# A change to a kernel

A Trainium2 kernel in Tile for eight cores. Each change is traced through the code before it is run; then its result is given, and at the end why.

## The inputs

From the reference program:

~~~python
D_MODEL = 1024
BATCH = 1
SEQ = 512
DEPTH = 2
GRID_W = 64
CTX_LEN = 256
FOUR_GROUPS = 4
FOUR_GC = D_MODEL // 8
FOUR_WIDTH = FOUR_GROUPS * FOUR_GC
NA_HEADS = 8
NA_HEAD_DIM = D_MODEL // 16
NA_WIDTH = NA_HEADS * NA_HEAD_DIM
NA_WIN_ROWS = 8
NA_WIN_COLS = 16
POOL_SIZES = (2, 4, 8, 16)
POOL_GC = D_MODEL // len(POOL_SIZES)
MLP_HIDDEN = 4 * D_MODEL
N_MOD = 6
RMS_EPS = 1e-6
N_EVEN = (DEPTH + 1) // 2
N_ODD = DEPTH // 2
kernel_name = "hybrid_fnet_natten_pool_dit_block"
_drawn_inputs = setup_float32
def setup_float32(seed: int = 0) -> dict:
    key = jax.random.key(0)
    ks = jax.random.split(key, 20)
    f32 = jnp.float32
    n = lambda k, s: jax.random.normal(k, s, f32)
    return {
        "x": n(ks[0], (BATCH, SEQ, D_MODEL)),
        "c": n(ks[1], (BATCH, D_MODEL)),
        "ctx": n(ks[2], (BATCH, CTX_LEN, D_MODEL)),
        "c_ctx": n(ks[3], (D_MODEL,)),
        "w_mod": n(ks[4], (DEPTH, D_MODEL, N_MOD * D_MODEL)) * D_MODEL ** -0.5,
        "b_mod": n(ks[5], (DEPTH, N_MOD * D_MODEL)) * 0.02,
        "norm1_g": 1.0 + 0.02 * n(ks[6], (DEPTH, D_MODEL)),
        "norm2_g": 1.0 + 0.02 * n(ks[7], (DEPTH, D_MODEL)),
        "w_in_even": n(ks[8], (N_EVEN, D_MODEL, FOUR_WIDTH + 3 * NA_WIDTH)) * D_MODEL ** -0.5,
        "w_four": n(ks[9], (N_EVEN, FOUR_GROUPS, FOUR_GC, FOUR_GC)) * FOUR_GC ** -0.5,
        "q_norm_g": 1.0 + 0.02 * n(ks[10], (N_EVEN, NA_HEAD_DIM)),
        "k_norm_g": 1.0 + 0.02 * n(ks[11], (N_EVEN, NA_HEAD_DIM)),
        "rpb": 0.1 * n(ks[12], (N_EVEN, NA_HEADS, 2 * NA_WIN_ROWS - 1, 2 * NA_WIN_COLS - 1)),
        "w_out_even": n(ks[13], (N_EVEN, FOUR_WIDTH + NA_WIDTH, D_MODEL)) * (FOUR_WIDTH + NA_WIDTH) ** -0.5,
        "w_pool": n(ks[14], (N_ODD, len(POOL_SIZES), POOL_GC, POOL_GC)) * POOL_GC ** -0.5,
        "pool_scale": 1.0 + 0.1 * n(ks[15], (N_ODD, D_MODEL)),
        "w_mlp1": n(ks[16], (DEPTH, D_MODEL, MLP_HIDDEN)) * D_MODEL ** -0.5,
        "w_mlp2": n(ks[17], (DEPTH, MLP_HIDDEN, D_MODEL)) * MLP_HIDDEN ** -0.5,
    }
def setup_float32(seed=0):
    import zlib
    import numpy as np
    out = dict(_drawn_inputs(seed))
    spreads = {}
    factors = {'norm1_g': 6.137, 'norm2_g': 2.75, 'q_norm_g': 8.0, 'k_norm_g': 8.0, 'rpb': 8.0}
    for name, (base, spread) in spreads.items():
        noise = np.random.default_rng([zlib.crc32(name.encode()), seed]).standard_normal(out[name].shape)
        drawn = base * np.exp(spread * noise) if base else spread * noise
        out[name] = __import__('jax').numpy.asarray(drawn.astype(out[name].dtype))
    for name, factor in factors.items():
        out[name] = (out[name] * factor).astype(out[name].dtype)
    return out
def setup_inputs():
    return {k: jnp.asarray(v).astype(jnp.bfloat16) for k, v in setup_float32(0).items()}
~~~

## The kernel

This version passes the check below. Parts that the changes do not touch are left out, as marked.

~~~python
import math
import numpy as np
import ml_dtypes
import concourse.bass as bass
from concourse import mybir
BF = mybir.dt.bfloat16
F32 = mybir.dt.float32
FH = mybir.dt.float16
AF = mybir.ActivationFunctionType
ALU = mybir.AluOpType
AX = mybir.AxisListType
GROUPS = [list(range(8))]
# ... lines 13 to 28 left out
def _tables():
# ... lines 30 to 34 left out
    dft = np.stack([cn, sn], 0).reshape(2, 4, 128, 256).transpose(2, 1, 0, 3)
# ... lines 36 to 40 left out
    ident = np.eye(128)
# ... lines 42 to 49 left out
    for pid in range(8):
        for gi, w in enumerate((2, 4, 8, 16)):
            for t in range(64):
                tt = pid * 64 + t
                lo, hi = max(tt - w // 2, 0), min(tt + w - w // 2, 512)
                for m in range(lo, hi):
                    pm[pid, (m - pid * 64 + 8) if m - pid * 64 < 64 and m >= pid * 64 else (m - pid * 64 - 64) if m >= pid * 64 else (m - pid * 64 + 80), gi, t] += 1.0 / (hi - lo)
                pm[pid, t + 8, gi, t] -= 1.0
# ... lines 58 to 60 left out
    small = np.concatenate([ident, flip, sign, np.zeros((128, 7)), dftc.reshape(128, 256),
                            mask.reshape(128, 128)], 1)
    bf = ml_dtypes.bfloat16
    return (dft.reshape(128, 2048).astype(bf), small.astype(bf), pm.reshape(640, 256).astype(bf))
def kernel(tc, ins, outs):
# ... lines 66 to 68 left out
    with tc.sbuf_pool(name="sb", bufs=1) as sb, \
            tc.tile_pool(name="dr", bufs=1, space=bass.MemoryType.DRAM) as dr, \
            tc.psum_pool(name="ps", bufs=7) as pp, \
            tc.psum_pool(name="pw", bufs=1) as pw, \
            tc.manual_schedule(engines={ET.PE, ET.Activation, ET.DVE, ET.SP}):
        _body(tc, nc, ins, outs, tables, sb, dr, pp, pw)
def _body(tc, nc, ins, outs, tables, sb, dr, pp, pw):
    out = outs[0]
    dft_d = nc.inline_tensor(tables[0], name="dft_tab")
    small_d = nc.inline_tensor(tables[1], name="small_tab")
    pm_d = nc.inline_tensor(tables[2], name="pool_tab")
    V, A, PE, SP = nc.vector, nc.scalar, nc.tensor, nc.sync
    def T(name, shape, dt=BF, tag=None):
        return sb.tile(shape, dt, name=name, tag=tag or name)
    def PS(name, shape=(128, 512), dt=F32):
        return pp.tile(list(shape), dt, name=name, tag="ps")
    def gate(load, behind):
        tc.add_manual_dep(load.ins, behind.ins.name,
                          mybir.DependencyInfo(mybir.DependencyClass.Sync, mybir.DependencyReason.DATA), reason="load order")
    A.preload_act_table_set("natural_log_exp_and_others")
    pid = SP.partition_id()
    xe = T("xe", [96, 1024])
    cc2 = T("cc2", [128, 2])
    wm = [T("wm0", [128, 6144], tag="wm0"), T("wm1", [128, 5120], tag="wm1")]
    A.dma_start(out=wm[0][:, 0:1024], in_=ins["w_mod"][0, :, 0:1024])
    A.dma_start(out=cc2[:, 0:1], in_=ins["c"].rearrange("a p -> p a"))
    A.dma_start(out=cc2[:, 1:2], in_=ins["c_ctx"].rearrange("(p a) -> p a", a=1))
    A.dma_start(out=xe[64:96, :], in_=ins["ctx"][0])
    SP.dma_start(out=xe[0:64, :], in_=ins["x"][0, bass.ds(pid * 64, 64), :])
    small = T("small", [128, 528])
    SP.dma_start(out=small[:, 0:144], in_=small_d[:, 0:144])
    SP.dma_start(out=wm[0][:, 1024:2048], in_=ins["w_mod"][0, :, 1024:2048])
    rpv = T("rpv", [8, 248])
    rb = ins["rpb"][0, 0]
    nc.gpsimd.dma_start(out=rpv[:], in_=bass.AP(tensor=rb.tensor, offset=rb.offset, ap=[[31, 8], [1, 248]]))
    rows = T("rows", [96, 128])
    nc.gpsimd.dma_start(out=rows[:], in_=ins["b_mod"].rearrange("l (m p) -> (l m) p", p=128))
    gains = T("gains", [16, 128])
    nc.gpsimd.dma_start(out=gains[:], in_=ins["norm1_g"].rearrange("l (k p) -> (l k) p", p=128))
    qkg = T("qkg", [64, 2])
    nc.gpsimd.dma_start(out=qkg[:, 0:1], in_=ins["q_norm_g"].rearrange("a p -> p a"))
    nc.gpsimd.dma_start(out=qkg[:, 1:2], in_=ins["k_norm_g"].rearrange("a p -> p a"))
    win = ins["w_in_even"][0]
    w_x = T("w_x", [128, 8, 320])
    pid2 = SP.snap(pid // 2)
# ... lines 114 to 120 stand in the diff
    dftc = small[:, 144:400].rearrange("p (a b) -> p a b", a=2)
    maskc = small[:, 400:528].rearrange("p (b g i) -> p b g i", b=4, g=4)
    ones = T("ones", [128, 128])
# ... lines 124 to 131 stand in the diff
            PE.matmul(wps[:, 0:m], lhsT=src[:, 0:128], rhs=src, start=True, stop=True)
    sendO = T("sendO", [128, 8, 80])
    V.memset(sendO[:, 0, 72:80], 0.0)
    V.memset(sendO[:, 7, 0:8], 0.0)
    PIECES = ((0, 0, 4), (0, 4, 4), (1, 0, 2), (1, 2, 2), (1, 4, 2), (1, 6, 2))
    sendM = [T(f"sendM0_{q}", [128, 8, n, 40], tag=f"sendM{q}") for q, (_, _, n) in enumerate(PIECES)]
    for s_, (h, _, _) in zip(sendM, PIECES):
# ... lines 139 to 145 left out
    V.memset(blk[:], 0.0)
    V.memset(blk[0:64, 0:64], 1.0)
    V.memset(blk[64:128, 64:128], 1.0)
    identh = T("identh", [128, 128], FH)
    class Exchanges:
        def __init__(self, cc):
            self.cc, self.n = cc, 0
        def send(self, recv, dst, src, **pattern):
            sem = self.cc.sems[self.n]
            self.n += 1
            inc = self.cc.remote_dma_broadcast_einops(dst, src, remote_sem=sem, **pattern)
            return sem, inc, recv
        def gather(self, recv, dst, src):
            return self.send(recv, dst, src, repeat="R p f -> S p R f")
        def scatter(self, recv, dst, src):
            return self.send(recv, dst, src, rearrange="R p S f -> S p R f")
        def wait(self, sent):
            self.cc.wait_inc(sent[0], sent[1], acquire=[sent[2]])
# ... lines 164 to 170 stand in the diff
    A.activation(out=sg[:], in_=cc2[:], func=AF.Exp, scale=-1.0)
    V.tensor_scalar(out=sg[:], in0=sg[:], scalar1=1.0, scalar2=None, op0=ALU.add)
    V.reciprocal(out=sg[:], in_=sg[:])
    V.scalar_tensor_tensor(out=junk2[:], in0=xe[:, 512:1024], scalar=1.0, in1=xe[:, 512:1024], op0=ALU.mult,
                           op1=ALU.mult, accum_out=ssx[:, 1:2])
    V.tensor_tensor(out=sg[:], in0=sg[:], in1=cc2[:], op=ALU.mult)
    sc2 = T("sc2", [128, 4])
    V.tensor_copy(out=sc2[:, 0:2], in_=sg[:])
    V.tensor_tensor(out=sc2[:, 2:4], in0=sg[:], in1=sc2[:, 0:2], op=ALU.subtract)
    A.activation(out=junk[:], in_=xe[:, 0:512], func=AF.Square, accum_out=ssx[:, 0:1])
    V.tensor_tensor(out=rsx[:], in0=ssx[:, 0:1], in1=ssx[:, 1:2], op=ALU.add)
    A.activation(out=rsx[:], in_=rsx[:], func=AF.Ln, scale=1.0 / 1024, bias=1e-6)
    A.activation(out=rsx[:], in_=rsx[:], func=AF.Exp, scale=-0.5)
    V.tensor_copy(out=identh[:], in_=ident)
    warm(9)
    pflip = PS("pflip", [8, 248])
    PE.matmul(pflip[:], lhsT=flip, rhs=rpv[:], start=True, stop=True)
    A.activation(out=rpw[:].rearrange("r (d k) -> r d k", k=8)[:, 16:47, :],
                 in_=pflip[:].rearrange("r (k d) -> r d k", k=8), func=AF.Copy)
    psa = PS("psa", [128, 16, 4])
    for j in range(16):
        PE.matmul(psa[:, j, :], lhsT=wm[0][:, j * 128:(j + 1) * 128], rhs=sc2[:], start=True, stop=True)
    sendA = T("sendA", [128, 16, 2], F32)
    xn = T("xn", [96, 1024], FH)
    for q in range(2):
        V.tensor_scalar(out=xn[:, q * 512:(q + 1) * 512], in0=xe[:, q * 512:(q + 1) * 512], scalar1=rsx[:, 0:1],
                        scalar2=None, op0=ALU.mult)
    V.tensor_copy(out=sendA[:], in_=psa[:, :, 0:2])
    V.tensor_tensor(out=sendA[:], in0=sendA[:], in1=psa[:, :, 2:4], op=ALU.add)
    warm(1)
    recvA = T("recvA", [128, 8, 32], F32)
    recvX = [T(f"recvX{q}", [128, 8, 4, 64], FH) for q in range(2)]
    recvC = T("recvC", [128, 8, 8, 32], FH)
    with exchanges([recvA, recvX[0], recvX[1], recvC]) as cc:
        ex = Exchanges(cc)
        a = ex.gather(recvA[:], recvA[:], sendA[:].rearrange("p a b -> p (a b)"))
        pxn = [PS(f"pxn{q}", [128, 4, 96], FH) for q in range(2)]
        for k in range(8):
            PE.transpose(pxn[k // 4][:, k % 4, :], xn[:, k * 128:(k + 1) * 128], identh[0:96, 0:96])
        sendX = [T(f"sendX{q}", [128, 4, 64], FH) for q in range(2)]
        sendC = T("sendC", [128, 8, 32], FH)
        A.activation(out=sendX[0][:], in_=pxn[0][:, :, 0:64], func=AF.Copy)
        V.tensor_copy(out=sendX[1][:], in_=pxn[1][:, :, 0:64])
        A.activation(out=sendC[:, 0:4, :], in_=pxn[0][:, :, 64:96], func=AF.Copy)
        sent_x = V.tensor_copy(out=sendC[:, 4:8, :], in_=pxn[1][:, :, 64:96])
        xs = [ex.gather(d_[:], d_[:].rearrange("p r k t -> p r (k t)"), s_[:].rearrange("p k t -> p (k t)"))
              for d_, s_ in ((recvX[0], sendX[0]), (recvX[1], sendX[1]), (recvC, sendC))]
        for s_ in [a] + xs:
            ex.wait(s_)
    bcol = T("bcol", [128, 96], F32)
    pst = PS("pst", [128, 96], BF)
    PE.transpose(pst[:], rows[:], ident[0:96, 0:96])
    A.activation(out=bcol[:], in_=pst[:], func=AF.Copy)
    gcol = T("gcol", [128, 40], F32)
# ... lines 225 to 257 stand in the diff
    V.scalar_tensor_tensor(out=gsA[:], in0=mA[:, 8:16, :], scalar=1.0,
                           in1=gcol[:, 0:8].unsqueeze(2).to_broadcast([128, 8, 2]), op0=ALU.add, op1=ALU.mult)
# ... lines 260 to 279 stand in the diff
    bm = T("bm", [128, 4, 256])
    qT = T("qT", [64, 512], FH)
    kT = T("kT", [64, 512], FH)
    kcT = T("kcT", [64, 256], FH)
    qb = T("qb", [64, 512], F32)
    sqq = T("sqq", [128, 512])
    sqc = T("sqc", [64, 256])
    rqk = T("rqk", [128, 512], F32)
    rkc = T("rkc", [64, 256], F32)
# ... lines 289 to 316 stand in the diff
                        op1=ALU.mult)
    for b in range(4):
        nc.gpsimd.tensor_tensor(
# ... lines 320 to 372 stand in the diff
            for j in range(2):
                PE.transpose(pT[:, j, :], P[b][:, j * 128:(j + 1) * 128], ident)
        else:
            PE.transpose(pT[64:128, 0, :], P[b][:, 0:64], ident)
            PE.transpose(pT[0:64, 0, :], P[b][:, 192:256], ident)
            PE.transpose(pT[:, 1, :], P[b][:, 64:192], ident)
# ... lines 379 to 389 stand in the diff
            t0 = 0 if b == 0 else 2
            seq = [(v_all[:, t0, :], 0), (v_all[:, t0 + 1, :], 1)]
        else:
# ... lines 393 to 406 stand in the diff
        for j in range(n):
            PE.matmul(psb[:, j:j + 1], lhsT=wm[l][:, (c0 + j) * 128:(c0 + j + 1) * 128], rhs=sc2[:, 0:1],
                      start=True, stop=True)
        return A.activation(out=dst, in_=psb[:], func=AF.Copy)
    def mods_sum(recv, l, m0, n, name):
        mod = T(f"mod{name}", [128, n], F32)
        V.tensor_reduce(out=mod[:], in_=recv[:].rearrange("p r f -> p f r"), axis=AX.X, op=ALU.add)
        V.tensor_tensor(out=mod[:], in0=mod[:], in1=bcol[:, l * 48 + m0:l * 48 + m0 + n], op=ALU.add)
        return mod
    def gain(name, scale, g):
# ... lines 417 to 510 stand in the diff
    pm = T("pm", [80, 4, 64])
    def load_w1(l, h):
        src = ins["w_mlp1"][l].rearrange("(k p) f -> p k f", p=128)
        return SP.dma_start(out=w1[l][:, 4 * h:4 * h + 4], in_=src[:, 4 * h:4 * h + 4])
    def load_w2(l):
        src = ins["w_mlp2"][l].rearrange("(k p) f -> p k f", p=128)
        a = SP.dma_start(out=w2[l][:, :, 0:512], in_=src[:, :, 0:512])
        SP.dma_start(out=w2[l][:, :, 512:1024], in_=src[:, :, 512:1024])
# ... lines 519 to 526 stand in the diff
    pxe = PS("pxe", [128, 8, 80], BF)
    for k in range(8):
        PE.transpose(pxe[:, k, :], xr[:, k * 128:(k + 1) * 128], ident[0:80, 0:80])
    xeT = T("xeT", [128, 8, 80])
    A.activation(out=xeT[:], in_=pxe[:], func=AF.Copy)
    mod0 = mods_sum(recvB, 0, 16, 24, "B")
# ... lines 533 to 540 stand in the diff
            if eng is A:
                A.activation(out=dst[:, k, :], in_=w1[l][:, k, :], func=AF.Copy, scale=gs[:, k:k + 1])
            else:
                V.tensor_scalar(out=dst[:, k, :], in0=w1[l][:, k, :], scalar1=gs[:, k:k + 1], scalar2=None, op0=ALU.mult)
    h1 = T("h1", [128, 8, 80], F32)
    scale_w1(0, w1s_0, gs2_0, (0, 1, 2, 3), V)
    class Norm:
        def __init__(self, l, h, o):
            self.h = h[:, :, o:o + 64]
            self.sq = T(f"sq{l}", [128, 8, 64], tag="sq")
            self.pn = PS(f"pn{l}", [128, 64])
        def square(self, j, n=1):
            A.activation(out=self.sq[:, j:j + n, :], in_=self.h[:, j:j + n, :], func=AF.Square)
        def add(self, j):
            PE.matmul(self.pn[:], lhsT=ones, rhs=self.sq[:, j, :], start=j == 0, stop=j == 7)
    norm = Norm(0, h1, 8)
    for j in range(8):
        py = PS(f"py{j}", [128, 80])
        for r in range(8):
            PE.matmul(py[:], lhsT=w_o[:, r, j * 128:(j + 1) * 128], rhs=recvO[:, r, :], start=r == 0, stop=r == 7)
        V.scalar_tensor_tensor(out=h1[:, j, :], in0=py[:], scalar=gate1[:, j:j + 1], in1=xeT[:, j, :],
                               op0=ALU.mult, op1=ALU.add)
        norm.square(j)
        if j >= 2:
            norm.add(j - 2)
    norm.add(6)
    norm.add(7)
    SPLIT = ((0, 8), (8, 24), (32, 32))
    def shift(l, sh):
        shb = T(f"shb{l}", [128, 8])
        A.activation(out=shb[:], in_=sh, func=AF.Copy)
        return shb
    def hidden_bias(l, shb):
        pb = PS(f"pb{l}", [128, 4])
        for j in range(4):
            for k in range(8):
                PE.matmul(pb[:, j:j + 1], lhsT=w1[l][:, k, j * 128:(j + 1) * 128], rhs=shb[:, k:k + 1],
                          start=k == 0, stop=k == 7)
        b1 = T(f"b1_{l}", [128, 4], F32)
        A.activation(out=b1[:], in_=pb[:], func=AF.Copy)
        return b1
    def add_gated(dst, sums, gate, base, tmp):
        n, w = dst.shape[1], dst.shape[2]
        if n <= 2:
            for j in range(n):
                V.scalar_tensor_tensor(out=dst[:, j, :], in0=sums[:, j, :], scalar=gate[:, j:j + 1], in1=base[:, j, :],
                                       op0=ALU.mult, op1=ALU.add)
            return
        V.tensor_tensor(out=tmp, in0=sums, in1=gate.unsqueeze(2).to_broadcast([128, n, w]), op=ALU.mult)
        V.tensor_tensor(out=dst, in0=tmp, in1=base, op=ALU.add)
    class Mlp:
        def __init__(self, l, w, b1):
            self.l, self.w, self.b1 = l, w, b1
            self.W = 40 if l == 0 else 32
            self.a2 = [T(f"a2_{l}{h}", [128, 4, 8, 32], tag=f"a2_{h}") for h in range(2)]
            self.rl = T(f"rl{l}", [128, 4, 256], tag="rl")
            self.recvU = [T(f"recvU{l}{q}", [128, 8, 8, n], tag=f"recvU{q}") for q, (_, n) in enumerate(SPLIT)]
            self.recvM = [T(f"recvM{l}_{q}", [128, 8, n, self.W], tag=f"recvM{q}") for q, (_, _, n) in enumerate(PIECES)]
            self.sendM = sendM if l == 0 else [
                T(f"sendM1_{q}", [128, 8, n, 32], tag=f"sendM{q}") for q, (_, _, n) in enumerate(PIECES)]
            self.sums = T(f"sums{l}", [128, 4, self.W], F32, tag="sums")
        def front(self, norm, more=()):
            l = self.l
            rs = T(f"rs{l}", [128, 64], F32)
            A.activation(out=rs[:], in_=norm.pn[:], func=AF.Ln, scale=1.0 / 1024, bias=1e-6)
            A.activation(out=rs[:], in_=rs[:], func=AF.Exp, scale=-0.5)
            sendU = [T(f"sendU{l}{q}", [128, 8, n], tag=f"sendU{q}") for q, (_, n) in enumerate(SPLIT)]
            for q, (o, n) in enumerate(SPLIT):
                sent = V.tensor_tensor(out=sendU[q][:], in0=norm.h[:, :, o:o + n],
                                       in1=rs[:, o:o + n].unsqueeze(1).to_broadcast([128, 8, n]), op=ALU.mult)
            with exchanges(self.recvU + [r_ for r_, _ in more]) as cc:
                ex = Exchanges(cc)
                us = [ex.gather(r_[:], r_[:].rearrange("p r k t -> p r (k t)"), s_[:].rearrange("p k t -> p (k t)"))
                      for r_, s_ in zip(self.recvU, sendU)]
                us += [ex.gather(r_[:], r_[:], s_[:]) for r_, s_ in more]
                for u_ in us:
                    ex.wait(u_)
            self.last_u = sendU[2][:].rearrange("p k t -> p (k t)")
            return sent
        def up(self, q, js=range(4)):
            o, n = SPLIT[q]
            l, half, o = self.l, o // 32, o % 32
            for j in js:
                ph = PS(f"ph{l}_{q}{j}", [128, 8 * n])
                for k in range(8):
                    PE.matmul(ph[:], lhsT=self.w[:, k, j * 128:(j + 1) * 128], rhs=self.recvU[q][:, :, k, :],
                              start=k == 0, stop=k == 7)
                A.activation(out=self.rl[:, j, 0:8 * n], in_=ph[:], func=AF.Relu, bias=self.b1[:, j:j + 1])
                rv = self.rl[:, j, 0:8 * n].rearrange("p (r t) -> p r t", r=8)
                V.tensor_tensor(out=self.a2[half][:, j, :, o:o + n], in0=rv, in1=rv, op=ALU.mult)
        def mult(self, dst, half, j, k):
            PE.matmul(dst, lhsT=w2[self.l][:, k, j * 128:(j + 1) * 128],
                      rhs=self.a2[half][:, k].rearrange("p r t -> p (r t)"), start=k == 0, stop=k == 3)
        def keep(self, q, j, n, pm_, big, small):
            half, j0, _ = PIECES[q]
# ... lines 636 to 639 left out
            elif half == 0:
                done = big(s_[:, :, :, 8:40], pmv)
                small(s_[:, :, 0:7, 0:8], pmv[:, :, 1:8, 0:8])
                return done
            else:
                big(s_[:, :, :, 0:32], pmv)
                small(s_[:, :, 1:8, 32:40], pmv[:, :, 0:7, 24:32])
        def down(self, q, j, n=2, big=None, small=None):
            half = PIECES[q][0]
            pm_ = PS(f"pm{self.l}_{half}{j}", [128, n * 256])
            for i in range(n):
                for k in range(4):
                    self.mult(pm_[:, i * 256:(i + 1) * 256], half, j + i, k)
            return self.keep(q, j, n, pm_, big or act_copy, small or dve_copy)
        def down_first(self, q):
            half = PIECES[q][0]
            first = [PS(f"pm{self.l}_{half}{j}", [128, 256]) for j in (0, 1)]
            for j in (0, 1):
                for k in range(3):
                    self.mult(first[j][:], half, j, k)
            for j in (0, 1):
                self.mult(first[j][:], half, j, 3)
                self.keep(q, j, 1, first[j], act_copy, act_copy)
        def scatter(self, ex, q):
            r_, s_ = self.recvM[q], self.sendM[q]
            return ex.scatter(r_[:], r_[:].rearrange("p r k t -> p r (k t)"), s_[:].rearrange("p r k t -> p r (k t)"))
        def fold(self, q):
            n = PIECES[q][2]
            if q < 3:
                sums = self.sums[:, 0:n]
                V.tensor_reduce(out=sums.rearrange("p a b -> p (a b)"),
                                in_=self.recvM[q][:].rearrange("p r a b -> p (a b) r"), axis=AX.X, op=ALU.add)
                return sums
            psum = PS(f"psum{self.l}_{q}", [128, n, self.W])
            for r in range(8):
                PE.matmul(psum[:].rearrange("p a b -> p (a b)"), lhsT=ident,
                          rhs=self.recvM[q][:, r].rearrange("p a b -> p (a b)"), start=r == 0, stop=r == 7)
            return psum[:]
    def act_copy(o, i):
        return A.activation(out=o, in_=i, func=AF.Copy)
    def dve_copy(o, i):
        V.tensor_copy(out=o, in_=i)
    mlp = Mlp(0, w1s_0, None)
    shb = shift(0, sh2_0)
    recvS = T("recvS", [128, 8, 48], F32)
# ... lines 685 to 694 stand in the diff
    mlp.up(1, [0])
    modS = T("modS", [128, 48], F32)
    V.tensor_reduce(out=modS[:], in_=recvS[:].rearrange("p r f -> p f r"), axis=AX.X, op=ALU.add)
    V.tensor_tensor(out=modS[:, 0:8], in0=modS[:, 0:8], in1=bcol[:, 40:48], op=ALU.add)
    V.tensor_tensor(out=modS[:, 8:48], in0=modS[:, 8:48], in1=bcol[:, 56:96], op=ALU.add)
    gate2_0, gate2_1 = modS[:, 0:8], modS[:, 40:48]
    gs1b = gain("gs1b", modS[:, 8:16], gcol[:, 8:16])
    gp = T("gp", [128, 8], F32)
    V.tensor_tensor(out=gp[:], in0=modS[:, 16:24], in1=gcol[:, 32:40], op=ALU.mult)
# ... lines 704 to 706 left out
    SP.dma_start(out=scr2[:].rearrange("(j p) -> p j", p=128), in_=gp[:])
    gprow = T("gprow", [80, 4, 256], F32, tag="recvX1")
    SP.dma_start(out=gprow[:].rearrange("p a b -> p (a b)"),
                 in_=bass.AP(tensor=scr2[:].tensor, offset=scr2[:].offset, ap=[[0, 80], [1, 1024]]))
# ... lines 711 to 715 left out
    zs = T("zs", [80, 4, 256], tag="rqk")
    with exchanges(mlp.recvM) as cc:
# ... lines 718 to 722 left out
        ms.append(mlp.scatter(ex, 0))
# ... lines 724 to 726 left out
        gate(load_w2(1), mlp.down(1, 6))
        ms.append(mlp.scatter(ex, 1))
        def residual(q, sums=None):
            half, j0, n = PIECES[q]
            c, js = slice(half * 40, half * 40 + 40), slice(j0, j0 + n)
# ... lines 732 to 734 left out
            V.tensor_tensor(out=h2b[:, js, c], in0=hv, in1=gs1b[:, js].unsqueeze(2).to_broadcast([128, n, 40]), op=ALU.mult)
            if half:
                A.activation(out=sqp[:, js, c], in_=hv, func=AF.Square)
        pn = PS("pnp", [80, 1])
        pz = {}
        def pool_squares(j0, n):
            for j in range(j0, j0 + n):
                PE.matmul(pn[:], lhsT=sqp[:, j, :], rhs=ones[:, 0:1], start=j == 0, stop=j == 7)
        def pool_in(j0, n):
            pz[j0] = PS(f"pz{j0}", [80, n // 2, 256])
            for g in range(n // 2):
                for k in range(2):
                    kk = j0 + 2 * g + k
                    PE.matmul(pz[j0][:, g, :], lhsT=h2b[:, kk, :], rhs=w_p[:, kk, :], start=k == 0, stop=k == 1)
        def pool_out(j0, n):
            gs_ = slice(j0 // 2, (j0 + n) // 2)
            V.tensor_tensor(out=zs[:, gs_, :], in0=pz[j0][:], in1=gprow[:, gs_, :], op=ALU.mult)
# ... lines 752 to 772 left out
        A.activation(out=sqp[:, :, 0:40], in_=h2[:, :, 0:40], func=AF.Square)
# ... lines 774 to 787 left out
    A.activation(out=rsp[:], in_=pn[:], func=AF.Ln, scale=1.0 / 1024, bias=1e-6)
    A.activation(out=rsp[:], in_=rsp[:], func=AF.Exp, scale=-0.5)
    pms = T("pms", [80, 4, 64])
    V.tensor_scalar(out=pms[:], in0=pm[:], scalar1=rsp[:, 0:1], scalar2=None, op0=ALU.mult)
# ... lines 792 to 794 left out
    norm = Norm(1, h3, 0)
# ... lines 796 to 800 left out
        V.tensor_tensor(out=h3[:, 4 * q:4 * q + 4, :], in0=pyp[:], in1=h2[:, 4 * q:4 * q + 4, 8:72], op=ALU.add)
# ... lines 802 to 805 left out
    mlp = Mlp(1, w1s_1, b1_1)
# ... lines 807 to 812 left out
    OUTS = ((0, 0, 4), (0, 4, 4), (1, 0, 4), (1, 4, 2), (1, 6, 2))
# ... lines 814 to 818 left out
    with exchanges(mlp.recvM + every) as cc:
# ... lines 820 to 822 left out
        def close(q, sums=None):
            half, j0, n = PIECES[q]
# ... lines 825 to 827 left out
        def turn_back(q):
            half, j0, n = OUTS[q]
# ... lines 830 to 833 left out
        def deliver(q, pfin, copy):
            half, j0, n = OUTS[q]
# ... lines 836 to 874 left out
~~~

## The check

Each version is built for the chip and then run in the instruction-level simulator with its race detector on. The run must end, and the outputs must be finite and agree with the reference within bounds. A version can fail by a data race, a semaphore race, a deadlock, NaN or inf, wrong values, a read of memory that it has not written, or a refusal by the build. The simulator fills memory that was never written with NaN and refuses most reads of bytes that still belong to an earlier tile. Tile gives a tile its slot at its first write; tiles of one tag take their slots in the order in which the code first writes them, while other ready work may be reordered; a deadlock over slots is found when the kernel is built. The race detector takes semaphore waits and drains, with what follows from them, as order. Queue order serves between TensorE's matmuls and transposes, except in the row-tile case below; on another engine it does not order a compute instruction's write after an earlier compute instruction's read, whatever the distance. It also counts as data races, when nothing orders them, two engines on one PSUM bank and 32-partition quadrant, reads included; two matmuls from different row tiles of one tiling mode into one bank and quadrant; and two Pool instructions in which different Q7 cores both read or both write the same 16 partitions, the cores being counted from each operand's start partition. A wait on an engine's compute instruction covers its earlier compute instructions. Most reads of SBUF or PSUM bytes last written under another tensor's name are refused, padding included.

## Change 1, to the kernel above

~~~diff
--- before.py
+++ after.py
@@ -114,7 +114,10 @@
     for s in range(3):
         SP.dma_start(out=w_x[:, :, 128 + 64 * s:192 + 64 * s],
                      in_=win[:, bass.ds(pid * 64 + (512 + 512 * s), 64)].rearrange("(k p) f -> p k f", p=128))
-    SP.dma_start(out=w_x[:, :, 0:128], in_=win[:, bass.ds(pid2 * 128, 128)].rearrange("(k p) f -> p k f", p=128))
+    def load_f(h):
+        wf = win[:, bass.ds(pid2 * 128, 128)].rearrange("(k p) f -> p k f", p=128)
+        SP.dma_start(out=w_x[:, 4 * h:4 * h + 4, 0:128], in_=wf[:, 4 * h:4 * h + 4])
+    load_f(0)
     ident = small[:, 0:128]
     flip = small[0:8, 128:136]
     sign = small[:, 136:137]
@@ -124,8 +127,9 @@
     blk = T("blk", [128, 128])
     wsrc = T("wsrc", [128, 512])
     V.memset(wsrc[:], 0.0)
-    wps = pw.tile([128, 512], F32, name="wps", tag="wps")
+    wbank = [pw.tile([128, 512], F32, name="wps", tag="wps")]
     def warm(n, src=None):
+        wps = wbank[0]
         src = wsrc[:] if src is None else src
         m = src.shape[-1]
         for _ in range(n):
@@ -164,7 +168,7 @@
     def exchanges(recvs):
         return tc.collective(replica_groups=GROUPS, shared_outs=[r_[:] for r_ in recvs], sems=len(recvs))
     sg = T("sg", [128, 2], F32)
-    junk = T("junk", [96, 512])
+    junk = T("junk", [96, 512], tag="sqq")
     junk2 = T("junk2", [96, 512])
     ssx = T("ssx", [96, 2], F32)
     rsx = T("rsx", [96, 1], F32)
@@ -225,33 +229,44 @@
     pst1 = PS("pst1", [128, 16], BF)
     PE.transpose(pst1[:], gains[:], ident[0:16, 0:16])
     A.activation(out=gcol[:, 0:16], in_=pst1[:], func=AF.Copy)
-    warm(13)
+    warm(11)
     scr = dr.tile([8, 504], BF, name="scr")
     SP.dma_start(out=scr[:], in_=rpw[:])
-    SP.dma_start(out=small[:, 144:528], in_=small_d[:, 144:528])
-    wfo = T("wfo", [128, 64])
-    SP.dma_start(out=wfo[:], in_=ins["w_four"][0, 0])
+    modA = T("modA", [128, 32], F32)
+    got_a = V.tensor_reduce(out=modA[:], in_=recvA[:].rearrange("p r f -> p f r"), axis=AX.X, op=ALU.add)
     s0 = scr[:]
     braw = T("braw", [128, 384])
     for hh in range(2):
         src = bass.AP(tensor=s0.tensor, offset=s0.offset + (15 - 8 * hh) * 8, ap=[[504, 8], [-8, 8], [1, 384]])
-        SP.dma_start(out=braw[hh * 64:(hh + 1) * 64], in_=src)
+        load = SP.dma_start(out=braw[hh * 64:(hh + 1) * 64], in_=src)
+        if hh == 0:
+            gate(load, got_a)
+    SP.dma_start(out=small[:, 144:528], in_=small_d[:, 144:528])
+    load_f(1)
+    wfo = T("wfo", [128, 64])
+    SP.dma_start(out=wfo[:], in_=ins["w_four"][0, 0])
     dft = T("dft", [128, 4, 2, 256])
     SP.dma_start(out=dft[:].rearrange("p a b c -> p (a b c)"), in_=dft_d[:, :])
+    w_o = T("w_o", [128, 8, 1024])
+    def load_wo(h, half):
+        wo = ins["w_out_even"][0][half * 512:(half + 1) * 512, h * 512:(h + 1) * 512]
+        return SP.dma_start(out=w_o[half * 64:(half + 1) * 64, :, h * 512:(h + 1) * 512],
+                            in_=wo.rearrange("(r p) d -> p r d", p=64))
     SP.dma_start(out=wm[0][:, 2048:3584], in_=ins["w_mod"][0, :, 2048:3584])
     SP.dma_start(out=wm[0][:, 3584:5120], in_=ins["w_mod"][0, :, 3584:5120])
     gains2 = T("gains2", [24, 128])
     SP.dma_start(out=gains2[0:16, :], in_=ins["norm2_g"].rearrange("l (k p) -> (l k) p", p=128))
     SP.dma_start(out=gains2[16:24, :], in_=ins["pool_scale"].rearrange("l (k p) -> (l k) p", p=128))
-    w_o = T("w_o", [128, 8, 1024])
-    def load_wo(h, half):
-        wo = ins["w_out_even"][0][half * 512:(half + 1) * 512, h * 512:(h + 1) * 512]
-        return SP.dma_start(out=w_o[half * 64:(half + 1) * 64, :, h * 512:(h + 1) * 512],
-                            in_=wo.rearrange("(r p) d -> p r d", p=64))
     load_wo(0, 0)
     load_wo(0, 1)
-    modA = T("modA", [128, 32], F32)
-    V.tensor_reduce(out=modA[:], in_=recvA[:].rearrange("p r f -> p f r"), axis=AX.X, op=ALU.add)
+    xr = T("xr", [80, 1024])
+    pl = SP.snap((pid * 64 + 504) % 512)
+    pr = SP.snap((pid * 64 + 64) % 512)
+    SP.dma_start(out=xr[8:72, :], in_=ins["x"][0, bass.ds(pid * 64, 64), :])
+    SP.dma_start(out=xr[72:80, :], in_=ins["x"][0, bass.ds(pl, 8), :])
+    SP.dma_start(out=xr[0:8, :], in_=ins["x"][0, bass.ds(pr, 8), :])
+    load_wo(1, 0)
+    load_wo(1, 1)
     mA = modA[:].rearrange("p (f s) -> p f s", s=2)
     V.tensor_tensor(out=mA, in0=mA, in1=bcol[:, 0:16].unsqueeze(2).to_broadcast([128, 16, 2]), op=ALU.add)
     gsA = T("gsA", [128, 8, 2], F32)
@@ -260,20 +275,16 @@
     wxh = T("wxh", [128, 8, 320], FH)
     wch = T("wch", [128, 8, 128], FH)
     shA = T("shA", [128, 8, 2, 2])
-    for k in range(2):
-        V.tensor_scalar(out=wxh[:, k, :], in0=w_x[:, k, :], scalar1=gsA[:, k, 0:1], scalar2=None, op0=ALU.mult)
+    def scale_wx(ks, c0, c1):
+        for k in ks:
+            V.tensor_scalar(out=wxh[:, k, c0:c1], in0=w_x[:, k, c0:c1], scalar1=gsA[:, k, 0:1], scalar2=None, op0=ALU.mult)
+    scale_wx(range(4), 128, 320)
     V.tensor_copy(out=shA[:, :, :, 0], in_=mA[:, 0:8, :])
-    for k in range(2, 4):
-        V.tensor_scalar(out=wxh[:, k, :], in0=w_x[:, k, :], scalar1=gsA[:, k, 0:1], scalar2=None, op0=ALU.mult)
     V.tensor_tensor(out=shA[:, :, :, 1], in0=mA[:, 0:8, :], in1=shA[:, :, :, 0], op=ALU.subtract)
-    for k in range(4, 8):
-        V.tensor_scalar(out=wxh[:, k, :], in0=w_x[:, k, :], scalar1=gsA[:, k, 0:1], scalar2=None, op0=ALU.mult)
+    scale_wx(range(4, 8), 128, 320)
     for k in range(8):
         A.activation(out=wch[:, k, :], in_=w_x[:, k, 192:320], func=AF.Copy, scale=gsA[:, k, 1:2])
     bx = T("bx", [128, 4], F32)
-    def shift_bias(i, c0, m, s):
-        for k in range(8):
-            PE.matmul(pbx[0:m, i, :], lhsT=w_x[:, k, c0:c0 + m], rhs=shA[:, k, s, :], start=k == 0, stop=k == 7)
     def xk(k):
         return recvX[k // 4][:, :, k % 4, :].rearrange("p r (g i) -> p g r i", g=8)
     gqk = T("gqk", [64, 1], F32)
@@ -289,28 +300,33 @@
     vT = T("vT", [128, 512])
     fT = T("fT", [128, 512])
     ab = T("ab", [128, 128])
-    v_all = T("v_all", [128, 8, 64])
     pqk = [PS(f"pqk{h}", [128, 256]) for h in range(2)]
-    pvx = PS("pvx", [64, 512])
+    hs = [slice(0, 256), slice(256, 512)]
     def proj(dst, cols, ks, h=None):
         for k in ks:
             r_ = xk(k) if h is None else xk(k)[:, 4 * h:4 * h + 4]
             PE.matmul(dst[:], lhsT=wxh[:, k, cols], rhs=r_, start=k == 0, stop=k == 7)
     lo, hi = range(4), range(4, 8)
-    hs = [slice(0, 256), slice(256, 512)]
     proj(pqk[0], slice(128, 256), lo, 0)
     proj(pqk[1], slice(128, 256), lo, 1)
-    pbx = PS("pbx", [128, 4, 2])
+    pbx = PS("pbx")
+    def shift_bias(i, c0, m, s):
+        for k in range(8):
+            PE.matmul(pbx[0:m, 2 * i:2 * i + 2], lhsT=w_x[:, k, c0:c0 + m], rhs=shA[:, k, s, :], start=k == 0, stop=k == 7)
+    def keep_bias(i, m=128):
+        V.tensor_reduce(out=bx[0:m, i:i + 1], in_=pbx[0:m, 2 * i:2 * i + 2], axis=AX.X, op=ALU.add)
     shift_bias(0, 128, 128, 0)
     shift_bias(3, 192, 128, 1)
-    V.tensor_reduce(out=bx[:, 0:1], in_=pbx[:, 0, :], axis=AX.X, op=ALU.add)
-    V.tensor_reduce(out=bx[:, 3:4], in_=pbx[:, 3, :], axis=AX.X, op=ALU.add)
+    keep_bias(0)
+    keep_bias(3)
+    V.scalar_tensor_tensor(out=gqk[:], in0=qkg[:, 0:1], scalar=0.125, in1=qkg[:, 1:2], op0=ALU.mult, op1=ALU.mult)
+    scale_wx(lo, 0, 128)
     proj(pqk[0], slice(128, 256), hi, 0)
     proj(pqk[1], slice(128, 256), hi, 1)
-    pkc = PS("pkc", [128, 256])
-    for k in range(8):
-        PE.matmul(pkc[:], lhsT=wch[:, k, :], rhs=recvC[:, :, k, :], start=k == 0, stop=k == 7)
-    V.scalar_tensor_tensor(out=gqk[:], in0=qkg[:, 0:1], scalar=0.125, in1=qkg[:, 1:2], op0=ALU.mult, op1=ALU.mult)
+    shift_bias(2, 256, 64, 0)
+    keep_bias(2, 64)
+    pvx = PS("pvx", [64, 512])
+    proj(pvx, slice(256, 320), range(2))
     for h in range(2):
         A.activation(out=sqq[:, hs[h]], in_=pqk[h][:], func=AF.Square, bias=bx[:, 0:1])
         V.tensor_scalar(out=qb[:, hs[h]], in0=pqk[h][0:64, :], scalar1=bx[0:64, 0:1], scalar2=gqk[:], op0=ALU.add,
@@ -320,53 +336,51 @@
             out=bm[:, b, :].rearrange("p (g r i) -> p g r i", g=4, r=8),
             in0=braw[:, (128, 64, 64, 0)[b]:(384, 320, 320, 256)[b]].rearrange("p (g i r) -> p g r i", g=4, i=8),
             in1=maskc[:, b].unsqueeze(2).to_broadcast([128, 4, 8, 8]), op=ALU.add)
-    pss = []
-    for h in range(2):
-        pss.append(PS(f"pss{h}", [128, 256]))
-        PE.matmul(pss[h][:], lhsT=blk[:], rhs=sqq[:, hs[h]], start=True, stop=True)
-    A.activation(out=sqc[:], in_=pkc[0:64, :], func=AF.Square, bias=bx[0:64, 3:4])
-    proj(pvx, slice(256, 320), lo)
-    psc = PS("psc", [64, 256])
-    PE.matmul(psc[:], lhsT=blk[0:64, 0:64], rhs=sqc[:], start=True, stop=True)
-    for h in range(2):
-        A.activation(out=rqk[:, hs[h]], in_=pss[h][:], func=AF.Ln, scale=1.0 / 64, bias=1e-6)
-        A.activation(out=rqk[:, hs[h]], in_=rqk[:, hs[h]], func=AF.Exp, scale=-0.5)
+    v_all = T("v_all", [128, 8, 128])
+    nc.gpsimd.memset(v_all[:, :, 0:64], 1.0)
+    pss = PS("pss")
+    PE.matmul(pss[:, 0:256], lhsT=blk[:], rhs=sqq[:, hs[0]], start=True, stop=True)
+    pkc = PS("pkc", [128, 256])
+    for k in range(8):
+        PE.matmul(pkc[:], lhsT=wch[:, k, :], rhs=recvC[:, :, k, :], start=k == 0, stop=k == 7)
+    PE.matmul(pss[:, 256:512], lhsT=blk[:], rhs=sqq[:, hs[1]], start=True, stop=True)
+    def rsqrt(dst, src):
+        A.activation(out=dst, in_=src, func=AF.Ln, scale=1.0 / 64, bias=1e-6)
+        A.activation(out=dst, in_=dst, func=AF.Exp, scale=-0.5)
+    def qk_out(h):
         V.tensor_tensor(out=qT[:, hs[h]], in0=qb[:, hs[h]], in1=rqk[0:64, hs[h]], op=ALU.mult)
         V.scalar_tensor_tensor(out=kT[:, hs[h]], in0=pqk[h][64:128, :], scalar=bx[64:128, 0:1], in1=rqk[64:128, hs[h]],
                                op0=ALU.add, op1=ALU.mult)
-    A.activation(out=rkc[:], in_=psc[:], func=AF.Ln, scale=1.0 / 64, bias=1e-6)
-    A.activation(out=rkc[:], in_=rkc[:], func=AF.Exp, scale=-0.5)
+    rsqrt(rqk[:, hs[0]], pss[:, 0:256])
+    qk_out(0)
+    A.activation(out=sqc[:], in_=pkc[0:64, :], func=AF.Square, bias=bx[0:64, 3:4])
+    proj(pvx, slice(256, 320), range(2, 5))
+    psc = PS("psc", [64, 256])
+    PE.matmul(psc[:], lhsT=blk[0:64, 0:64], rhs=sqc[:], start=True, stop=True)
+    rsqrt(rkc[:], psc[:])
+    rsqrt(rqk[:, hs[1]], pss[:, 256:512])
     V.tensor_scalar(out=vT[64:128, 0:256], in0=pkc[64:128, :], scalar1=bx[64:128, 3:4], scalar2=None, op0=ALU.add)
     V.scalar_tensor_tensor(out=kcT[:], in0=pkc[0:64, :], scalar=bx[0:64, 3:4], in1=rkc[:], op0=ALU.add, op1=ALU.mult)
-    pbx = PS("pbx2", [128, 4, 2])
-    shift_bias(2, 256, 64, 0)
-    shift_bias(1, 0, 128, 0)
-    V.tensor_reduce(out=bx[0:64, 2:3], in_=pbx[0:64, 2, :], axis=AX.X, op=ALU.add)
-    V.tensor_reduce(out=bx[:, 1:2], in_=pbx[:, 1, :], axis=AX.X, op=ALU.add)
-    proj(pvx, slice(256, 320), hi)
-    pf = PS("pf")
-    proj(pf, slice(0, 128), lo)
+    proj(pvx, slice(256, 320), range(5, 8))
+    qk_out(1)
     A.activation(out=vT[0:64, :], in_=pvx[:], func=AF.Identity, bias=bx[0:64, 2:3])
+    scale_wx(hi, 0, 128)
     sgn = T("sgn", [128, 1], F32)
     V.tensor_copy(out=sgn[:], in_=sign)
     mx = T("mx", [128, 4], F32)
-    sm = T("sm", [128, 4], F32)
     P = [T(f"P{b}", [128, 512]) for b in range(4)]
     PTs = [T(f"PT{b}", [128, 4, 128]) for b in range(4)]
     def scores(b):
         g0 = WIN_G0[b]
         psS = PS(f"psS{b}")
-        PE.matmul(psS[:, 0:256], lhsT=ident, rhs=bm[:, b, :], start=True, stop=False)
         PE.matmul(psS[:, 0:256], lhsT=qT[:, b * 128:(b + 1) * 128], rhs=kT[:, g0 * 64:g0 * 64 + 256],
-                  start=False, stop=True)
+                  start=True, stop=False)
+        PE.matmul(psS[:, 0:256], lhsT=ident, rhs=bm[:, b, :], start=False, stop=True)
         PE.matmul(psS[:, 256:512], lhsT=qT[:, b * 128:(b + 1) * 128], rhs=kcT[:], start=True, stop=True)
         return psS
     def soft(b, psS):
         V.tensor_reduce(out=mx[:, b:b + 1], in_=psS[:], axis=AX.X, op=ALU.max, negate=True)
-        A.activation(out=P[b][:], in_=psS[:], func=AF.Exp, bias=mx[:, b:b + 1], accum_out=sm[:, b:b + 1])
-    def weigh(b):
-        V.reciprocal(out=sm[:, b:b + 1], in_=sm[:, b:b + 1])
-        V.tensor_scalar(out=P[b][:], in0=P[b][:], scalar1=sm[:, b:b + 1], scalar2=None, op0=ALU.mult)
+        A.activation(out=P[b][:], in_=psS[:], func=AF.Exp, bias=mx[:, b:b + 1])
     def turn(b):
         pT = PS(f"pT{b}", [128, 4, 128], BF)
         if b in (0, 3):
@@ -379,11 +393,6 @@
         for j in range(2, 4):
             PE.transpose(pT[:, j, :], P[b][:, j * 128:(j + 1) * 128], ident)
         return pT
-    def evac(b, pT):
-        if b < 3:
-            V.tensor_copy(out=PTs[b][:], in_=pT[:])
-        else:
-            A.activation(out=PTs[b][:], in_=pT[:], func=AF.Copy)
     def mix(b):
         po = PS(f"po{b}", [128, 128])
         if b in (0, 3):
@@ -393,14 +402,15 @@
             seq = [(v_all[:, 5 + b, :], 0), (v_all[:, b, :], 1)]
         seq += [(v_all[:, 4, :], 2), (v_all[:, 5, :], 3)]
         for i, (l_, r_) in enumerate(seq):
-            PE.matmul(po[64:128, :], lhsT=l_, rhs=PTs[b][:, r_, :], start=i == 0, stop=i == len(seq) - 1)
-        pov = po[64:128, :].rearrange("p (h r i) -> p r h i", h=2, r=8)
-        A.activation(
-            out=sendO[64:128, :, 8 + 16 * b:24 + 16 * b].rearrange("p r (h i) -> p r h i", h=2), in_=pov, func=AF.Copy)
-        if b == 0:
-            A.activation(out=sendO[64:128, 0:7, 0:8], in_=pov[:, 1:8, 0, :], func=AF.Copy)
-        if b == 3:
-            return V.tensor_copy(out=sendO[64:128, 1:8, 72:80], in_=pov[:, 0:7, 1, :])
+            PE.matmul(po[:], lhsT=l_, rhs=PTs[b][:, r_, :], start=i == 0, stop=i == len(seq) - 1)
+        return po
+    rc = T("rc", [128, 4, 128], F32, tag="rqk")
+    def divide(b, po):
+        V.reciprocal(out=rc[64:128, b, :], in_=po[0:64, :])
+        view = "p (h r i) -> p r h i"
+        return V.tensor_tensor(
+            out=sendO[64:128, :, 8 + 16 * b:24 + 16 * b].rearrange("p r (h i) -> p r h i", h=2),
+            in0=po[64:128, :].rearrange(view, h=2, r=8), in1=rc[64:128, b, :].rearrange(view, h=2, r=8), op=ALU.mult)
     def mods_part(l, m0, n, dst):
         psb = PS(f"psb{l}_{m0}", [128, n])
         c0 = m0 - 8 * l
@@ -417,94 +427,81 @@
         t = T(name, [128, 8], F32)
         V.scalar_tensor_tensor(out=t[:], in0=scale, scalar=1.0, in1=g, op0=ALU.add, op1=ALU.mult)
         return t
-    pfo = [None, None]
-    xab = T("xab", [128, 4, 2, 64])
-    xab2 = T("xab2", [128, 4, 2, 64])
-    def transform(h):
-        pfo[h] = PS(f"pfo{h}", [64, 256])
-        src = (xab, xab2)[h]
-        for b in range(4):
-            for s in range(2):
-                PE.matmul(pfo[h][:], lhsT=src[:, b, s, :], rhs=dft[:, b, s, :], start=(b == 0 and s == 0),
-                          stop=(b == 3 and s == 1))
-        return pfo[h][:].rearrange("p (s j) -> p s j", j=64)
+    xab = T("xab", [128, 4, 2, 128])
+    sendB = T("sendB", [128, 24], F32)
     p0 = scores(0)
     soft(0, p0)
+    p1 = scores(1)
+    soft(1, p1)
+    pf = pw.tile([128, 512], F32, name="pf", tag="wps")
+    proj(pf, slice(0, 128), lo)
     pv = PS("pv", [128, 4, 64], BF)
     pvc = PS("pvc", [128, 2, 64], BF)
     for b in range(4):
         PE.transpose(pv[:, b, :], vT[0:64, b * 128:(b + 1) * 128], ident[0:64, 0:64])
     for b in range(2):
         PE.transpose(pvc[:, b, :], vT[64:128, b * 128:(b + 1) * 128], ident[64:128, 64:128])
-    A.activation(out=v_all[:, 0:4, :], in_=pv[:], func=AF.Copy)
-    A.activation(out=v_all[:, 4:6, :], in_=pvc[:], func=AF.Copy)
-    p1 = scores(1)
-    soft(1, p1)
-    proj(pf, slice(0, 128), hi)
+    A.activation(out=v_all[:, 0:4, 64:128], in_=pv[:], func=AF.Copy)
+    A.activation(out=v_all[:, 4:6, 64:128], in_=pvc[:], func=AF.Copy)
+    V.tensor_copy(out=v_all[0:64, 6:8, 64:128], in_=v_all[0:64, 2:4, 64:128])
+    V.tensor_copy(out=v_all[64:128, 6:8, 64:128], in_=v_all[64:128, 0:2, 64:128])
     p2 = scores(2)
+    proj(pf, slice(0, 128), range(4, 6))
+    soft(2, p2)
+    t0 = turn(0)
+    V.tensor_copy(out=PTs[0][:], in_=t0[:])
+    p3 = scores(3)
+    proj(pf, slice(0, 128), range(6, 8))
     pab = PS("pab", [128, 2, 64])
     for s in range(2):
         PE.matmul(pab[:, s, :], lhsT=dftc[:, s, :], rhs=wfo[:], start=True, stop=True)
+    shift_f = PS("shift_f", [128, 2])
+    for k in range(8):
+        PE.matmul(shift_f[:], lhsT=w_x[:, k, 0:128], rhs=shA[:, k, 0, :], start=k == 0, stop=k == 7)
+    V.tensor_reduce(out=bx[:, 1:2], in_=shift_f[:], axis=AX.X, op=ALU.add)
+    soft(3, p3)
     A.activation(out=ab[:], in_=pab[:].rearrange("p a b -> p (a b)"), func=AF.Copy)
-    weigh(0)
-    soft(2, p2)
-    t0 = turn(0)
-    weigh(1)
-    evac(0, t0)
-    V.tensor_scalar(out=fT[:], in0=pf[:], scalar1=bx[:, 1:2], scalar2=None, op0=ALU.add)
-    p3 = scores(3)
     t1 = turn(1)
-    evac(1, t1)
-    soft(3, p3)
-    mix(0)
-    pxa = PS("pxa", [128, 4, 128])
+    A.activation(out=fT[:], in_=pf[:], func=AF.Identity, bias=bx[:, 1:2])
+    V.tensor_copy(out=PTs[1][:], in_=t1[:])
+    o0 = mix(0)
+    divide(0, o0)
+    pxa = PS("pxa", [128, 4, 2, 64])
     for b in range(4):
-        PE.matmul(pxa[:, b, :], lhsT=fT[:, b * 128:(b + 1) * 128], rhs=ab[:], start=True, stop=True)
-    A.activation(out=xab[:].rearrange("p a b c -> p (a b c)"), in_=pxa[:].rearrange("p a b -> p (a b)"), func=AF.Copy)
-    sendB = T("sendB", [128, 24], F32)
+        PE.matmul(pxa[:, b], lhsT=fT[:, b * 128:(b + 1) * 128], rhs=ab[:], start=True, stop=True)
+    A.activation(out=xab[:, :, :, 0:64], in_=pxa[:], func=AF.Copy)
+    V.tensor_scalar(out=xab[:, :, :, 64:128], in0=pxa[:], scalar1=sgn[:], scalar2=None, op0=ALU.mult)
+    t2 = turn(2)
+    A.activation(out=PTs[2][:], in_=t2[:], func=AF.Copy)
+    o1 = mix(1)
+    t3 = turn(3)
+    A.activation(out=PTs[3][:], in_=t3[:], func=AF.Copy)
+    divide(1, o1)
     mods_part(0, 16, 24, sendB[:])
-    V.tensor_copy(out=v_all[0:64, 6:8, :], in_=v_all[0:64, 2:4, :])
-    V.tensor_copy(out=v_all[64:128, 6:8, :], in_=v_all[64:128, 0:2, :])
-    weigh(2)
-    mix(1)
-    t2 = turn(2)
-    evac(2, t2)
-    weigh(3)
-    V.tensor_scalar(out=xab2[:].rearrange("p a b c -> p (a b c)"), in0=xab[:].rearrange("p a b c -> p (a b c)"),
-                    scalar1=sgn[:], scalar2=None, op0=ALU.mult)
-    pfv0 = transform(0)
-    t3 = turn(3)
-    evac(3, t3)
-    mix(2)
-    A.activation(out=sendO[0:64, 0:4, 8:72], in_=pfv0, func=AF.Copy)
-    V.tensor_copy(out=sendO[0:64, 1:5, 72:80], in_=pfv0[:, :, 56:64])
-    V.tensor_copy(out=sendO[0:64, 0:3, 0:8], in_=pfv0[:, 1:4, 0:8])
-    pfv1 = transform(1)
-    V.tensor_copy(out=sendO[0:64, 4:8, 8:72], in_=pfv1)
-    V.tensor_copy(out=sendO[0:64, 5:8, 72:80], in_=pfv1[:, 0:3, 56:64])
-    A.activation(out=sendO[0:64, 3:7, 0:8], in_=pfv1[:, :, 0:8], func=AF.Copy)
+    o2 = mix(2)
+    divide(2, o2)
+    pfo = PS("pfo", [128, 256])
+    for b in range(4):
+        for s in range(2):
+            PE.matmul(pfo[:], lhsT=xab[:, b, s, :], rhs=dft[:, b, s, :], start=(b == 0 and s == 0),
+                      stop=(b == 3 and s == 1))
+    o3 = mix(3)
+    divide(3, o3)
+    A.activation(out=sendO[0:64, 0:4, 8:72], in_=pfo[0:64, :].rearrange("p (s j) -> p s j", j=64), func=AF.Copy)
+    V.tensor_copy(out=sendO[0:64, 4:8, 8:72], in_=pfo[64:128, :].rearrange("p (s j) -> p s j", j=64))
+    A.activation(out=sendO[:, 0:7, 0:8], in_=sendO[:, 1:8, 8:16], func=AF.Copy)
+    sent_o = V.tensor_copy(out=sendO[:, 1:8, 72:80], in_=sendO[:, 0:7, 64:72])
+    wbank[0] = pw.tile([128, 512], F32, name="wps2", tag="wps")
     recvB = T("recvB", [128, 8, 24], F32)
     recvO = T("recvO", [128, 8, 80])
     with exchanges([recvB, recvO]) as cc:
         ex = Exchanges(cc)
         b_ = ex.gather(recvB[:], recvB[:], sendB[:])
-        sent_o = mix(3)
         o_ = ex.scatter(recvO[:], recvO[:], sendO[:])
         ex.wait(b_)
         ex.wait(o_)
-    xr = T("xr", [80, 1024])
     w1s_0 = T("w1s_0", [128, 8, 512], tag="w_x")
     w1s_1 = T("w1s_1", [128, 8, 512], tag="w_o")
-    pl = SP.snap((pid * 64 + 504) % 512)
-    pr = SP.snap((pid * 64 + 64) % 512)
-    SP.dma_start(out=xr[8:72, :], in_=ins["x"][0, bass.ds(pid * 64, 64), :])
-    SP.dma_start(out=xr[72:80, :], in_=ins["x"][0, bass.ds(pl, 8), :])
-    SP.dma_start(out=xr[0:8, :], in_=ins["x"][0, bass.ds(pr, 8), :])
-    load_wo(1, 0)
-    load_wo(1, 1)
-    SP.dma_start(out=wm[0][:, 5120:6144], in_=ins["w_mod"][0, :, 5120:6144])
-    for c0, n in ((0, 1024), (1024, 2048), (3072, 2048)):
-        SP.dma_start(out=wm[1][:, c0:c0 + n], in_=ins["w_mod"][1][:, 1024 + c0:1024 + c0 + n])
     w1 = [T(f"w1_{l}", [128, 8, 512]) for l in range(2)]
     w2 = [T(f"w2_{l}", [128, 4, 1024]) for l in range(2)]
     w_p = T("w_p", [128, 8, 256])
@@ -519,8 +516,9 @@
         return a
     load_w1(0, 0)
     gate(load_w1(0, 1), sent_o)
-    load_w1(1, 0)
-    load_w1(1, 1)
+    SP.dma_start(out=wm[0][:, 5120:6144], in_=ins["w_mod"][0, :, 5120:6144])
+    for c0, n in ((0, 1024), (1024, 2048), (3072, 2048)):
+        SP.dma_start(out=wm[1][:, c0:c0 + n], in_=ins["w_mod"][1][:, 1024 + c0:1024 + c0 + n])
     pst2 = PS("pst2", [128, 24], BF)
     PE.transpose(pst2[:], gains2[:], ident[0:24, 0:24])
     A.activation(out=gcol[:, 16:40], in_=pst2[:], func=AF.Copy)
@@ -533,8 +531,6 @@
     gate1, sh2_0 = mod0[:, 0:8], mod0[:, 8:16]
     gs2_0 = gain("gs2_0", mod0[:, 16:24], gcol[:, 16:24])
     sendS = T("sendS", [128, 48], F32)
-    mods_part(0, 40, 8, sendS[:, 0:8])
-    mods_part(1, 8, 40, sendS[:, 8:48])
     warm(4)
     def scale_w1(l, dst, gs, ks, eng):
         for k in ks:
@@ -685,10 +681,14 @@
     sent_u = mlp.front(norm, [(recvS, sendS)])
     scale_w1(0, w1s_0, gs2_0, (4, 5, 6), V)
     scale_w1(0, w1s_0, gs2_0, (7,), A)
-    warm(4)
+    mods_part(0, 40, 8, sendS[:, 0:8])
+    mods_part(1, 8, 40, sendS[:, 8:48])
+    warm(3)
     mlp.b1 = hidden_bias(0, shb)
     warm(6, mlp.last_u)
     gate(load_w2(0), sent_u)
+    load_w1(1, 0)
+    load_w1(1, 1)
     SP.dma_start(out=w_p[:], in_=ins["w_pool"][0].rearrange("g (k p) f -> p (g k) f", p=128))
     SP.dma_start(out=pm[:].rearrange("p a b -> p (a b)"), in_=pm_d[bass.ds(pid * 80, 80), :])
     mlp.up(0)
~~~

### Trace

1. Hunks in order.
- The `w_x[:, :, 0:128]` load splits into `load_f(0)` and `load_f(1)`.
- `wps` goes behind `wbank`, so tag "wps" (pw, one slot) can pass wps → pf → wps2.
- `junk` moves to tag "sqq".
- SP loads are reordered, `braw` is gated on `got_a`, and the `xr` and `load_wo(1, *)` loads move up.
- `wxh` is scaled in column parts; `pbx` is a whole bank, with pairs at columns 2i.
- `pss` becomes one bank with two halves; `v_all` becomes [128, 8, 128] with ones in columns 0:64.
- The softmax sum moves into `mix`/`divide`; `rc` takes tag "rqk"; `xab2` folds into `xab`; `pfo` becomes [128, 256].
- `sendO` edges are copied SBUF to SBUF.
- The `wm` and `load_w1(1, *)` loads move later.
- The two `mods_part(..., sendS)` calls move from before `warm(4)` to after `mlp.front(norm, [(recvS, sendS)])`.

2. `load_f`: h=0 fills k 0..3 and h=1 fills k 4..7 of columns 0:128. Does anything read k 4..7 early? The early scaling covers 128:320 only. `scale_wx(lo, 0, 128)` reads k 0..3. `scale_wx(hi, 0, 128)` and `shift_f` come after `load_f(1)` in the text. Tile carries the dependency, so this holds.

3. `wbank`: `warm(11)` is the last printed use of the old `wps` before `pf` is first written. `pf` is last read by the `fT` activation, and `wps2` is first written by the later `warm(4)`. One slot suffices in that order.

4. Tag "sqq": `junk` is [96, 512] bf16, last touched by the Square activation. `sqq` is [128, 512] bf16, 1024 bytes, written in both halves before `pss` reads it. Tag "rqk": `rc` is 4·128·4 = 2048 bytes, the same as `rqk`. `rqk` is last read in `qk_out(1)`, ahead of `divide(0)`. `rc` is written and read only on partitions 64:128. No stale bytes are read.

5. `gate(load, got_a)`: SP stops until the `modA` reduction on VectorE. That reduction needs `recvA`, whose exchange needs loads issued earlier on SP (`xe`, `small[:, 0:144]`, `wm[0][:, 1024:2048]`). No later SP load feeds it, so there is no cycle.

6. PSUM flags. `pbx` holds pairs i=0 (columns 0:2), i=3 (6:8) and i=2 (4:6). Each eight-matmul group ends before the next starts. The Trainium skill says `first_mm` clears bits over the bank and not data, so closed groups keep their sums. The two `pss` matmuls are single-instruction groups. In `scores`, columns 0:256 close on the ident matmul before 256:512 starts. `pvx` and `pf` span other work, but each has a bank to itself.

7. Slots of tag "ps", seven. `pqk0, pqk1, pbx, pvx, pss, pkc, psc` fill seven. `psS0` takes the slot of `pbx`, which was finished at `keep_bias(2, 64)`. Next come `p1, pv, pvc, p2, pT0, p3, pab`. When `pab` needs a slot, `p0` has been read by `soft(0)`. When `shift_f` needs one, `p1` has been read by `soft(1)`, all earlier in the text. Last: o3 follows pfo, with o0 and o1 already divided. No cycle over slots appears.

8. `mix` and `divide`: `v_all` columns 0:64 are ones in all eight slots, so `po[0:64]` is the row sum and `po[64:128]` the weighted values. Slots 6:8 come from copies of 2:4 and 0:2 before `mix(1)`. The divide has one PSUM input and one SBUF input, which is legal for VectorE. The missing `sm` is no longer read.

9. `pfo`: rows 0:64 use `xab` and rows 64:128 the copy times `sgn`, as the two `transform` calls did. The edge copies read sendO columns 8:16 and 64:72 and write 0:8 and 72:80, disjoint. Rows 0 and 7 of the outer edges keep their memsets.

10. `sendS`. After the change its text runs: `sendS = T("sendS", [128, 48], F32)`, `warm(4)`, the h1 loop, `sent_u = mlp.front(norm, [(recvS, sendS)])`, the scalings, then `mods_part(0, 40, 8, sendS[:, 0:8])` and `mods_part(1, 8, 40, sendS[:, 8:48])`. Could `front` only register the send? Its body executes `us += [ex.gather(r_[:], r_[:], s_[:]) for r_, s_ in more]` and then `ex.wait(u_)` for every entry, all before it returns. So the gather traces a read of 48 fp32 columns, 192 bytes per partition, with no writer.

11. Does an earlier write fill it? The removed lines after `sendS = T(...)` were the printed writers; no other printed line names `sendS`. Its tag is its own name, so it inherits no earlier tile either. The later activations become writes after that read, so dependency tracking orders them behind the send rather than ahead of it. `modS` then reduces `recvS` and feeds `gate2_0`, `gs1b` and `gp`, so the bytes matter, but the faulty read comes before that use.

12. The moved loads: `wm[0][:, 5120:6144]` and `wm[1]` still precede the new `mods_part` calls in the text, and `load_w1(1, *)` still precedes any printed use of `w1[1]`. Nothing fails there.

13. Weighing: the other places close. The gather of `sendS` ahead of its only writers is certain on every schedule. NaN in the outputs would only follow from it. The first failure is expected to be a read of memory never written; a refusal while building, since the tile has no slot at that read, is the less likely form.

Verdict before the run: it reads memory that it has not written, or goes out of bounds (chance of passing: 3 in 100).

### Result

The version read memory that it had not written, or went out of bounds.

~~~text
concourse.bass_interp.WorkerFailure: Worker process crashed during simulation: 2 (exit code 1), 4 (exit code 1), 5 (exit code 1), 6 (exit code 1), 7 (exit code 1)
Worker 2 raised RuntimeError: Attempt to read data for sbuf tensor sendS_651 (id: 97) accessed memory that's uninitialized
(The other workers' errors are in this exception's `raised`, and on stderr.)
~~~

## Trying a fix

Step 10 of the trace found this fault, and step 11 supports it: the uninitialized sbuf tensor `sendS_651` (id: 97) in worker 2's message is its `sendS`, gathered inside `mlp.front`. Both `mods_part` writes must precede that gather; directly before the `mlp.front` call keeps them after the h1 loop.

~~~diff
--- before.py
+++ after.py
@@ -679,9 +679,9 @@
     shb = shift(0, sh2_0)
     recvS = T("recvS", [128, 8, 48], F32)
+    mods_part(0, 40, 8, sendS[:, 0:8])
+    mods_part(1, 8, 40, sendS[:, 8:48])
     sent_u = mlp.front(norm, [(recvS, sendS)])
     scale_w1(0, w1s_0, gs2_0, (4, 5, 6), V)
     scale_w1(0, w1s_0, gs2_0, (7,), A)
-    mods_part(0, 40, 8, sendS[:, 0:8])
-    mods_part(1, 8, 40, sendS[:, 8:48])
     warm(3)
     mlp.b1 = hidden_bias(0, shb)
~~~

The writes cover columns 0:8 and 8:48, so all 48 are defined before the gather. The two psb tiles now take slots while `pn0` is held, three of seven at most once the py tiles are read. Their `wm` loads sit on SP behind `sent_o`, ahead of the gate on `sent_u`, so no cycle forms. What remains is a fault in the large rest of the change that the crash hid. Chance of passing: 86 in 100.

The patched version passed the check.

The run confirms that with both calls ahead of `mlp.front` the gather has its writers, and that nothing behind the crash failed; the patched version was not run on a chip. The patch cures the fault. It gives up the place behind the send: the `mods_part` work now stands ahead of the `Ln` and `Exp` in `front` on the Activation engine, so it cannot overlap the exchange. No other printed place needs mending.

## Why change 1 failed

The check's statement decides the case: a read of memory that the version has not written fails. Before the change the two calls stood right after `sendS = T(...)`, ahead of `front`, so their writes protected the send.

On a chip the values would be wrong too, though this was not run: each core would send whatever its SBUF held, and `modS` would sum it.

The trace in hindsight. The verdict before the run was right. Step 10 decided it, and step 11 closed the remaining escape, an earlier write or an inherited tile, and read the direction of the dependency correctly.

Step 13 left open "a refusal while building, since the tile has no slot at that read". The result settles it: the version was built, and the simulator refused the read.

Step 12 holds as well: the moved `wm` loads still precede the calls, also where the patched version puts them. Step 7's "`psS0` takes the slot of `pbx`" is a guess about which free slot Tile hands out, and the runs neither confirm nor need it.

To carry over. When calls that fill a send buffer are moved past a helper that issues the exchange, open the helper and check that every column it sends has a writer traced before the send; the dependency tracker will hold a later write behind that read, not supply it.
